# A change to a kernel

A Trainium2 kernel in raw Bass. Each change is traced through the code before it is run; then its result is given, and at the end why.

## The inputs

From the reference program:

~~~python
D_MODEL = 1024
BATCH = 1
SEQ = 256
DEPTH = 1
GRID_W = 64
CTX_LEN = 256
EPS = 1e-6
RET_HEADS = 4
RET_QK_DIM = 128
RET_V_DIM = 256
RET_QK_WIDTH = RET_HEADS * RET_QK_DIM
RET_V_WIDTH = RET_HEADS * RET_V_DIM
RET_CHUNK = 128
ROPE_BASE = 10000.0
HY_WIDTH = 512
HY_SHORT = 3
HY_POS_DIM = 33
HY_BANDS = (HY_POS_DIM - 1) // 2
HY_FFN = 64
HY_DECAY_TARGET = 1e-2
HY_FAST_PCT = 0.3
HY_SLOW_PCT = 1.5
N_GROUPS = 4
EXPERTS_PER_GROUP = 8
N_EXPERTS = N_GROUPS * EXPERTS_PER_GROUP
TOP_K = 2
EXPERT_HIDDEN = 512
MOE_BLOCK = 128
IN_WIDTH = 2 * RET_QK_WIDTH + 2 * RET_V_WIDTH + 3 * HY_WIDTH + 2 * D_MODEL
IN_SPLITS = (RET_QK_WIDTH, 2 * RET_QK_WIDTH, 2 * RET_QK_WIDTH + RET_V_WIDTH, 2 * RET_QK_WIDTH + 2 * RET_V_WIDTH, 2 * RET_QK_WIDTH + 2 * RET_V_WIDTH + 3 * HY_WIDTH, 2 * RET_QK_WIDTH + 2 * RET_V_WIDTH + 3 * HY_WIDTH + D_MODEL)
DEPTH_2 = 2
GROUP_W = D_MODEL // N_GROUPS
HEAD_DIM = 64
N_HEADS = GROUP_W // HEAD_DIM
NA_WIN_ROWS = 8
NA_WIN_COLS = 16
def setup_inputs(seed=0):
    out = dict(first_inputs(seed))
    for name, value in second_inputs(seed + 1).items():
        if name != "x":
            out[name + "_2"] = value
    return out
def setup_inputs(seed=0):
    import zlib
    import numpy as np
    out = dict(_drawn_inputs(seed))
    spreads = {}
    factors = {'norm1_g': 3.118,
     'norm2_g': 2.702,
     'b_in': 4.908,
     'hy_conv_b': 6.227,
     'hy_ffn_b1': 8.0,
     'hy_ffn_freq': 7.681,
     'hy_ffn_b2': 8.0,
     'router_group_b': 8.0,
     'router_expert_b': 7.102,
     'norm1_g_2': 8.0,
     'norm2_g_2': 4.669,
     'na_rpb_2': 59.807,
     'sgu_ln_g_2': 8.0,
     'sgu_ln_b_2': 8.0,
     'sgu_b_2': 8.0,
     'diff_lq1_2': 8.0,
     'diff_lk1_2': 8.0,
     'diff_lq2_2': 8.0,
     'diff_lk2_2': 8.0,
     'diff_subln_g_2': 64.0,
     'final_g_2': 9.064}
    for name, (base, spread) in spreads.items():
        noise = np.random.default_rng([zlib.crc32(name.encode()), seed]).standard_normal(out[name].shape)
        drawn = base * np.exp(spread * noise) if base else spread * noise
        out[name] = jnp.asarray(drawn.astype(out[name].dtype))
    for name, factor in factors.items():
        out[name] = (out[name] * factor).astype(out[name].dtype)
    return out
~~~

## The kernel

This version passes the check below. Parts that the changes do not touch are left out, as marked.

~~~python
from contextlib import ExitStack, contextmanager
import math
import numpy as np
import concourse.bass as bass
from concourse import mybir
F32 = mybir.dt.float32
ALU = mybir.AluOpType
ACT = mybir.ActivationFunctionType
AX_X = mybir.AxisListType.X
P = 128
D = 1024
DT = D // P
T = 256
TT = T // P
# ... lines 15 to 24 left out
HY_FFN = 64
GROUPS = 4
PER_GROUP = 8
EXPERTS = GROUPS * PER_GROUP
# ... lines 29 to 31 left out
QUAD = 4
QUADS = EXPERTS // QUAD
IN_W = 2 * QK_W + 2 * V_W + 3 * HY + 2 * D
LAYERS = 2
# ... lines 36 to 55 left out
def offsets(table):
    out, at = {}, 0
# ... lines 58 to 61 left out
def build(nc, a, out):
    ctx = ExitStack()
    with ctx:
        def sem(name):
            return ctx.enter_context(nc.semaphore(name))
        def sb(name, shape, scope=ctx):
            return scope.enter_context(nc.sbuf_tensor(name, shape, F32))
        bank = [ctx.enter_context(nc.psum_tensor(f"bank{i}", [P, 512], F32)) for i in range(8)]
# ... lines 70 to 74 left out
        chunks = []
# ... lines 76 to 79 left out
        at = {}
# ... lines 81 to 108 left out
        def expert_piece(q, m, n):
            return a[EXPERT_W[m]][q, n].rearrange("p (x c) -> p x c", x=QUAD)
# ... lines 111 to 114 left out
        ctx_views.update({(CTX_FF1 + j // 2, j % 2): wide("w_ff1_2", j, 0, n=GW) for j in range(16)})
# ... lines 116 to 131 stand in the diff
                     ("x", 4), ("x", 0)]]
# ... lines 133 to 173 left out
        def load_ahead(sp, last, upto=None):
            while issued[0] < (len(chunks) if upto is None else upto):
                c = issued[0]
                if before_it[c] and before_it[c][-1] > last:
                    break
                for b in before_it[c]:
                    if b not in settled:
                        sp.wait_ge(*freed[b])
                sp.dma_start(chunk_tile(c, chunks[c].shape[2]), chunks[c]).then_inc(slot_loaded[slot_of[c]], 16)
                issued[0] += 1
# ... lines 184 to 188 left out
        def S(name):
            if name not in sems:
                if spare:
                    sems[name] = spare.pop()
                else:
                    sems[name] = sem(f"signal{made[0]}")
                    made[0] += 1
                counts[name] = 0
            return sems[name]
        @contextmanager
        def stage():
# ... lines 200 to 209 left out
            for name in [n for n in sems if not n.endswith("_order")]:
                retired.append(sems.pop(name))
# ... lines 212 to 233 left out
        hT = sb("hT", [P, DT, 2 * T])
        tmp = sb("tmp", [P, DT, 2 * T])
        conds = sb("conds", [P, DT, 4])
        cond_pair = sb("cond_pair", [P, 2, DT, 32])
# ... lines 238 to 240 left out
        mods = [sb(f"mod{i}", [P, 48, 2]) for i in range(1 + LAYERS)]
        mod = mods[0]
# ... lines 243 to 248 stand in the diff
            return base[:, o:o + (w if n is None else n)]
        def col(name, i=0, n=1):
            return cols[:, col_at[name][0] + i:col_at[name][0] + i + n]
        class Modulations:
            def __init__(self, jobs, sums, turned, part, ident, tag="ada"):
# ... lines 254 to 260 stand in the diff
                if c >= self.depth:
                    pe.wait_ge(S(self.parted), c - self.depth + 1)
                for k in range(DT):
                    for j in range(4):
                        mm = pe.matmul(self.sums[c % self.depth][32 * j:32 * j + 32, 0:P], cond_pair[:, pair, k, :],
# ... lines 266 to 274 stand in the diff
                if c >= self.depth:
                    pe.wait_ge(S(self.added), c - self.depth + 1)
                pe.transpose(self.turned[c % self.depth][:, 0:P], self.part[c % self.depth][:, 0:P], self.ident)\
                    .then_inc(S(self.turns), 1)
            def act(self, act, c):
                act.wait_ge(S(self.chunk), c + 1)
                if c >= self.depth:
                    act.wait_ge(S(self.turns), c - self.depth + 1)
# ... lines 283 to 291 stand in the diff
            first_chunk = at[name][0]
            where = at[name] if isinstance(at[name], list) else [first_chunk + n for n in range(4)]
            return [(where[n], mod[:, 4 * (first + n):4 * (first + n) + 4, :], pair) for n in range(4)]
# ... lines 295 to 308 left out
        xs, cs = slice(0, T), slice(T, 2 * T)
        with ExitStack() as b1:
# ... lines 311 to 333 left out
            with ExitStack() as br:
# ... lines 335 to 338 left out
                with ExitStack() as qkv:
# ... lines 340 to 346 left out
                    turns = scratch[0:HY_FFN, 2 * T:3 * T]
# ... lines 348 to 426 left out
                    with stage() as block:
# ... lines 428 to 513 left out
                        def _(dve):
# ... lines 515 to 555 left out
                                all_of(dve, *[nc.vector.tensor_scalar(D_of(h), two_tiles(E1("after")), log_g[:, h:h + 1], None,
                                                                      ALU.mult) for h in range(HEADS)])
# ... lines 558 to 618 left out
                            dve.wait_ge(S("ada_added"), len(ada_jobs))
                            add_ada_bias(mods[0], 4 * ADA0, 48, col("ada_b", 4 * ADA0, 48 - 4 * ADA0))
                        @block.scalar
                        def _(act):
# ... lines 623 to 637 left out
                            act.dma_start(conds[:, :, :], a["conds"]).then_inc(S("conds_loaded"), 16)
# ... lines 639 to 704 left out
                    ZS = V[:, TT + 1, :].rearrange("p (f c) -> p f c", f=2)
# ... lines 706 to 712 stand in the diff
                        @block.tensor
                        def _(pe):
# ... lines 715 to 788 left out
                            wait_chunk(pe, at["hy_o"][0])
# ... lines 790 to 801 left out
                            for i in range(DT):
                                c = at["ret_o"][0] + i // 4
                                if i % 4 == 0:
# ... lines 805 to 810 stand in the diff
                                    mm = pe.matmul(bank[i % 4][:, 0:T], w[:, k, (i % 4) * P:(i % 4 + 1) * P], oT[:, k, :],
# ... lines 812 to 815 left out
                            for i in range(DT):
# ... lines 817 to 829 left out
                                if i == 3:
# ... lines 831 to 847 stand in the diff
                            tt, stt = nc.vector.tensor_tensor, nc.vector.scalar_tensor_tensor
                            def add_out(i):
                                dve.wait_ge(S("out_tile"), i + 1)
                                stt(out=xT[:, i, :], in0=bank[i % 4][:, 0:T], scalar=mods[0][:, 16 + i, 0:1], in1=xT[:, i, :],
                                    op0=ALU.mult, op1=ALU.add).then_inc(S("out_added"), 1)
                            def add_square(n):
# ... lines 854 to 856 left out
                                tt(tmp[:, n, cs], tmp[:, n - 1, cs], tmp[:, n, cs], ALU.add).then_inc(S("x_sq_added"), 1)
# ... lines 858 to 910 left out
                            for i in range(DT):
# ... lines 912 to 914 left out
                                if i in (1, 4):
# ... lines 916 to 922 stand in the diff
                            for i in range(DT):
                                dve.wait_ge(S("mix_tile"), DT + i + 1)
                                tt(gates[:, i, :], bank[i % 4][:, 0:T], gates[:, i, :], ALU.mult).then_inc(S("mix_out"), 1)
                                dve.wait_ge(S("mix_out"), DT + i + 1)
# ... lines 927 to 932 stand in the diff
                                    dve.wait_ge(S("ctx_sq_added"), j)
                                tt(tmp[:, 0:m, xs], tmp[:, 0:m, xs], tmp[:, m:2 * m, xs], ALU.add)\
# ... lines 935 to 940 left out
                            for k in range(DT):
# ... lines 942 to 945 left out
                                if k == 7:
# ... lines 947 to 954 stand in the diff
                                                         scale=log_g[:, d * HEADS + h:d * HEADS + h + 1])\
                                        .then_inc(S("q_row"), 1)
                            for t in range(TT):
                                act.wait_ge(S("z_turned"), t + 1)
                                nc.scalar.copy(zt[:, t, :], bank[4 + t][:, :]).then_inc(S("zt_ready"), 1)
                            ada.act(act, 0)
                            for n in range(2 * HEADS):
# ... lines 962 to 964 left out
                                nc.scalar.copy(ST[:, n, :], bank[4 + n % 2][:, 0:VD]).then_inc(S("state_out"), 1)
                            ada.act(act, 1)
                            for n in range(4):
                                act.wait_ge(S("z_spec"), n + 1)
                                nc.scalar.copy((ZR, ZR, ZS, ZS)[n][:, n % 2, :], bank[n][:, :]).then_inc(S("z_spec_out"), 1)
# ... lines 970 to 977 left out
                            for h in range(HEADS):
# ... lines 979 to 982 left out
                                nc.scalar.copy(src, bank[h][:, :].rearrange("p (a t) -> p a t", a=2)).then_inc(S("ret_out"), 1)
# ... lines 984 to 996 left out
                            for i in range(4):
                                act.wait_ge(S("out_added"), i + 1)
                                nc.scalar.activation(tmp[:, i, cs], xT[:, i, :], ACT.Square).then_inc(S("x_sq"), 1)
# ... lines 1000 to 1002 left out
                            for k in range(DT):
                                act.wait_ge(S("ctx_unit"), k + 1)
                                nc.scalar.activation(hT[:, k, cs], hT[:, k, cs], ACT.Identity, bias=mods[1][:, k, 1:2])
                                if k % 2 == 1:
# ... lines 1007 to 1012 stand in the diff
        with ExitStack() as b2:
# ... lines 1014 to 1023 left out
            flag = sb("flag", [P, 1], b2)
            flag_i = b2.enter_context(nc.sbuf_tensor("flag_i", [P, 1], mybir.dt.int32))
# ... lines 1026 to 1042 left out
            def K(name):
                if name not in kept:
                    kept[name] = sem("ctx_" + name)
                return kept[name]
# ... lines 1047 to 1085 left out
            def ctx_pe(pe, g, i):
# ... lines 1087 to 1158 left out
            def ctx_act(act, g, i):
                if g < CTX_IN + 4:
                    n = 4 * (g + 1) + i
                    if n < OUT_TILE:
                        section, j = 2 * (g + 1) + i // 2, i % 2
                        act.wait_ge(K("tile"), n + 1)
                        p = ctx_bank(n)[:, 0:T]
                        if section == 0:
                            ins = nc.scalar.copy(aT_c[:, j, :], p)
                        elif section == 1:
                            ins = nc.scalar.activation(naq_c[:, j, :], p, ACT.Copy, scale=-HD ** -0.5)
                        elif section == 2:
                            ins = nc.scalar.copy(nak[:, j, cs], p)
                        elif section == 3:
                            ins = nc.scalar.copy(nav[:, 2 + j, :], p)
                        elif section == 4:
                            ins = nc.scalar.activation(su_c[:, j, :], p, ACT.Gelu_apprx_tanh)
                        elif section == 5:
                            ins = nc.scalar.activation(sv_c[:, j, :], p, ACT.Gelu_apprx_tanh)
                        elif section == 6:
                            ins = nc.scalar.activation(dfq_c[:, j, :], p, ACT.Copy, scale=-DQ ** -0.5)
                        elif section == 7:
                            ins = nc.scalar.copy(dfk[:, j, cs], p)
                        else:
                            ins = nc.scalar.copy(dfv[:, 2 + j, :], p)
                        ins.then_inc(K("evac_s"), 1)
                    if g == 0 and i == 1:
                        act.wait_ge(K("lam_sums"), 1)
                        nc.scalar.activation(lam_sum[:, :], lam_sum[:, :], ACT.Exp).then_inc(K("lam_exp"), 1)
                    if g == 2 and i == 1:
                        act.wait_ge(K("var"), 1)
                        nc.scalar.activation(lnst_c[:, :, 1:2], lnst_c[:, :, 1:2], ACT.Sqrt, bias=eps[:, 0:1],
                                             scale=1.0 / GW).then_inc(K("std"), 1)
                    if g == 2 and i == 3:
                        for j in range(2):
                            act.wait_ge(K("cdft"), j + 1)
                            nc.scalar.copy(yT_c[:, j, :], bank[4 + j][:, 0:T]).then_inc(K("four"), 1)
                elif 0 <= 4 * g + i - CTX_OUT < DT:
                    n = 4 * g + i - CTX_OUT
                    act.wait_ge(K("evac_v"), n + 1)
                    nc.scalar.activation(sq_c[:, n, :], cT[:, n, :], ACT.Square).then_inc(K("n2_sq"), 1)
                elif CTX_FF1 <= g < CTX_FF2:
                    n = 4 * (g - CTX_FF1) + i
                    act.wait_ge(K("tile"), FF1_TILE + n + 1)
                    nc.scalar.activation(ff_c(n), ctx_bank(FF1_TILE + n)[:, 0:T], ACT.Relu).then_inc(K("evac_s"), 1)
# ... lines 1204 to 1322 left out
            def attend_act(act, s):
                if s < UNITS:
                    if s >= 2:
                        act.wait_ge(K("turn"), s - 1)
# ... lines 1327 to 1336 left out
                if 2 <= s < UNITS + 2:
                    kind, h, t = unit(s - 2)
                    act.wait_ge(K("turn"), s - 1)
# ... lines 1340 to 1400 left out
            with ExitStack() as s:
                h_tok = sb("h_tok", [P, TT, D], s)
                pick = sb("pick", [P, TT, EXPERTS * CAP], s)
                spread = sb("spread", [P, QUADS, T], s)
                rowsT = sb("rowsT", [P, DT, NS], s)
                hid = sb("moe_hidden", [P, HIDDEN], s)
                hidT = hid[:, :].rearrange("p (h c) -> p h c", h=HT)
# ... lines 1408 to 1414 stand in the diff
                    return slots[:, at:at + n].rearrange("p (t c) -> p t c", t=TT)
                L = scratch(0, TT, GROUPS + EXPERTS)
                small = scratch(72, TT, 16)
                wide4 = [scratch(104 + 8 * i, TT, GROUPS) for i in range(3)]
# ... lines 1419 to 1421 left out
                logits = tmp[0:GROUPS + EXPERTS, 4, 0:T]
# ... lines 1423 to 1434 left out
                OVER = 1 + 2 * HT
# ... lines 1436 to 1443 stand in the diff
                    return {1: (0, 1), 3: (2, 3)}.get(i, ())
                with stage() as block:
                    @block.tensor
                    def _(pe):
# ... lines 1448 to 1459 left out
                        def up_piece(q, m, n):
                            for k in range(2):
                                c = expert_chunk[q, m, n, k]
                                wait_chunk(pe, c)
                                w = chunk_tile(c, HIDDEN)
                                for x in range(QUAD):
                                    mm = pe.matmul(up[m][x * CAP:(x + 1) * CAP, :],
                                                   rowsT[:, 2 * n + k, x * CAP:(x + 1) * CAP], w[:, x, :],
                                                   start=n == k == 0, stop=n == 3 and k == 1)
                                mm.then_inc(S("moe_up"), 1)
                                freed[c] = (S("moe_up"), 16 * q + 8 * m + 2 * n + k + 1)
                        def turn(q):
                            pe.wait_ge(S("moe_hid"), q + 1)
                            for h in range(HT):
                                mm = pe.transpose(up[0][:, h * NS:(h + 1) * NS], hid[:, h * P:(h + 1) * P], ident)
                            mm.then_inc(S("moe_turn"), 1)
# ... lines 1476 to 1485 left out
                        def scatter(q, half_d):
                            if half_d == 0:
                                pe.wait_ge(S("moe_y"), 2 * q + 2)
                                pe.wait_ge(S("moe_rows"), 2 * min(q + 1, QUADS - 1) + 2)
                            for k in range(4 * half_d, 4 * half_d + 4):
                                if k >= 4 and k % 2 == 0:
                                    pe.wait_ge(S("moe_added"), DT * q + k - 2)
                                mm = pe.matmul(side[(k // 2) % 2][:, (k % 2) * T:(k % 2 + 1) * T], yb[:, k * P:(k + 1) * P],
                                               spread[:, q, :], start=True, stop=True)
                                if k % 2 == 1:
# ... lines 1496 to 1525 stand in the diff
                        pe.matmul(bank[4][:, 32:64], C0("before"), chosen[:, 1, :], start=False, stop=True)
# ... lines 1527 to 1535 stand in the diff
                                pe.wait_ge(S("spread_out"), n - 1)
                            for j in range(2):
                                for t in range(TT):
# ... lines 1539 to 1548 stand in the diff
                                               skip_group_check=True)
                            mm.then_inc(S("over_pe"), 1)
                            with pe.Fori(0, EXPERTS) as e:
# ... lines 1552 to 1555 left out
                                with pe.Fori(0, HT) as h:
# ... lines 1557 to 1566 left out
                                                       over_hid, start=False, stop=True, skip_group_check=True)
# ... lines 1568 to 1574 stand in the diff
                                    scatter(q - 1, i)
                                if q == QUADS and i == 2:
# ... lines 1577 to 1587 stand in the diff
                                break
                            for i in range(4):
                                ctx_pe(pe, 3 * q + 1, i)
# ... lines 1591 to 1606 left out
                        pe.wait_ge(S("moe_added"), DT * QUADS)
                        tail.pe(pe, 0)
                    @block.sync
                    def _(sp):
                        sp.dma_start(rows2[:, :], a["rows2"].to_broadcast([P, n_rows2])).then_inc(K("tables"), 16)
                        sp.dma_start(c2[:, :], a["const2"]).then_inc(K("tables"), 16)
                        for h in range(2):
                            sp.dma_start(sgu_b[h * HD:(h + 1) * HD, :, :, :],
                                         a["sgu_b"][h:h + 1].to_broadcast([HD, LAYERS, 2, P])).then_inc(K("tables"), 16)
                        sp.dma_start(sgu_w[:, :, :, :], a["sgu_wT"]).then_inc(K("tables"), 16)
                        tail.load(sp)
                    @block.scalar
                    def _(act):
# ... lines 1620 to 1646 stand in the diff
                            nc.scalar.copy(spread[:, 2 * n:2 * n + 2, :],
                                           bank[4 + n % 2][:, :].rearrange("p (j t) -> p j t", j=2)).then_inc(S("spread_out"), 1)
                        with if_over(act):
                            with act.Fori(0, QUADS) as q:
                                with act.Fori(0, QUAD) as x:
                                    with act.Fori(0, HT) as h:
# ... lines 1653 to 1660 left out
                                        act.wait_ge(S("over_pe"), (q * QUAD + x) * OVER + h * 2 + 3)
# ... lines 1662 to 1667 stand in the diff
                                if q == QUADS and i == 0:
                                    act.wait_ge(S("small_gains"), 1)
                                    nc.scalar.activation(root_ready, eps_squared, ACT.Sqrt)
                                if q == QUADS and i < 2:
                                    for k in range(4 * i, 4 * i + 4):
                                        act.wait_ge(S("moe_added"), DT * (QUADS - 1) + k + 1)
# ... lines 1674 to 1685 left out
                            for i in range(4):
                                ctx_act(act, 3 * q + 2, i)
                                if i == 0:
                                    act.wait_ge(S("moe_turn"), q + 1)
                                    nc.scalar.copy(hidT, four(up[0])).then_inc(S("moe_hidT"), 1)
# ... lines 1691 to 1695 left out
                            nc.scalar.copy(yb[:, 0:512], up[1][:, :]).then_inc(S("moe_y"), 1)
# ... lines 1697 to 1707 left out
                    def _(dve):
                        def rows(q):
                            dve.wait_ge(S("moe_gather"), 2 * q + 2)
                            nc.vector.tensor_copy(rowsT[:, 4:8, :], four(side[1])).then_inc(S("moe_rows"), 1)
# ... lines 1712 to 1733 left out
                        for k in range(DT):
                            nc.vector.scalar_tensor_tensor(out=hT[:, k, xs], in0=xT[:, k, :], scalar=gain[:, k, 0:1],
                                                           in1=rstd[:, xs], op0=ALU.mult, op1=ALU.mult)\
                                .then_inc(S("n2_unit"), 1)
# ... lines 1738 to 1754 stand in the diff
                        do(ts(U, one1, -2e30, None, ALU.mult))
                        do(tt(E, E, U, ALU.add))
# ... lines 1757 to 1763 stand in the diff
                        dve.wait_ge(S("ranked"), 1)
# ... lines 1765 to 1776 left out
                        do(tt(one1, one1, w32(sc(7)), ALU.mult))
# ... lines 1778 to 1784 stand in the diff
                            for t in range(TT):
                                e = slice(h * EXPERTS // 2, (h + 1) * EXPERTS // 2)
                                part = lambda x: x[:, t, :].rearrange("p (e c) -> p e c", c=CAP)[:, e, :]
# ... lines 1788 to 1794 stand in the diff
                            dve.wait_ge(S("spread_turned"), QUADS // 2)
                            nc.vector.memset(zeros, 0.0).then_inc(S("over_dve"), 1)
                            with dve.Fori(0, EXPERTS) as e:
# ... lines 1798 to 1805 left out
                            dve.wait_ge(S("over_pe"), EXPERTS * OVER + 1)
# ... lines 1807 to 1811 left out
                            dve.wait_ge(S("over_dve"), EXPERTS * OVER + 1 + DT)
                        rows(0)
                        for q in range(QUADS + 1):
                            if q == QUADS:
                                g3 = col("final_norm_g", 0, 8)
                                dve.wait_ge(S("moe_up"), 16 * QUADS)
# ... lines 1818 to 1870 left out
                            nc.vector.tensor_copy(yb[:, 512:1024], up[0][:, :]).then_inc(S("moe_y"), 1)
# ... lines 1872 to 1874 left out
            W = sb("second_work", [P, FT, T], second)
# ... lines 1876 to 1883 left out
            ada_part = [W[:, i, :] for i in (30, 31)]
# ... lines 1885 to 1906 left out
            def turned(u):
# ... lines 1908 to 2432 left out
def constants():
    f64 = np.float64
    f32 = np.float32
    ident = np.eye(P, dtype=f32)
# ... lines 2437 to 2497 left out
def kernel(**inputs):
# ... lines 2499 to 2521 left out
    arrays = {
        "xT": tokens_last(x["x"]), "ctxT": tokens_last(x["ctx"]),
        "conds": np.stack([v.reshape(DT, P).T for v in (x["c"], x["c_ctx"], x["c_2"], x["c_ctx_2"])], -1),
# ... lines 2525 to 2536 stand in the diff
        "expert_w1": up_pieces(x["expert_w1"][0]), "expert_w3": up_pieces(x["expert_w3"][0]),
        "expert_w2": x["expert_w2"][0].reshape(QUADS, QUAD, HT, P, 2, D // 2).transpose(0, 2, 4, 3, 1, 5)
                     .reshape(QUADS, 2 * HT, P, SLOT),
# ... lines 2540 to 2549 left out
~~~

## The check

Each version is built for the chip and then run in the instruction-level simulator with its race detector on. The run must end, and the outputs must be finite and agree with the reference within bounds. A version can fail by a data race, a semaphore race, a deadlock, NaN or inf, wrong values, a read of memory that it has not written, or a refusal by the build. The simulator fills memory that was never written with NaN and refuses most reads of bytes that still belong to an earlier tile.

## Change 1, to the kernel above

~~~diff
--- before.py
+++ after.py
@@ -116,16 +116,19 @@
         ctx_views.update({(CTX_FF2 + j, b): ff2_half(0, j, b) for j in range(8) for b in range(2)})
         ctx_chunk = {(-1, b): at["ada2_router_beside"][b] for b in range(2)}
         expert_chunk = {}
+        def plan_pieces(g, pieces):
+            for n in pieces:
+                for k in range(2):
+                    expert_chunk[g // 3, g % 3, n, k] = len(chunks)
+                    chunks.append(expert_piece(g // 3, g % 3, 2 * n + k))
+        plan_pieces(0, (0, 1))
         for g in range(CTX_END):
             for b in range(2):
                 if (g, b) in ctx_views:
                     ctx_chunk[g, b] = len(chunks)
                     chunks.append(ctx_views[g, b])
                 if g < 3 * QUADS:
-                    for n in range(2 * b, 2 * b + 2):
-                        for k in range(2):
-                            expert_chunk[g // 3, g % 3, n, k] = len(chunks)
-                            chunks.append(expert_piece(g // 3, g % 3, 2 * n + k))
+                    plan_pieces(g, (2 + b,) if g == 0 else (2 * b, 2 * b + 1))
         expert_end = len(chunks)
         IN_ORDER = [[("x", n) for n in (6, 7, 1, 2, 3, 5, 8, 4, 0)],
                     [("c", 7), ("c", 2), ("x", 6), ("x", 7), ("x", 1), ("x", 2), ("x", 3), ("c", 3), ("x", 5), ("x", 8), ("c", 8),
@@ -243,6 +246,7 @@
         gain = sb("gain", [P, DT, 2])
         base = sb("base", [P, n_base])
         router_b = sb("router_b", [P, GROUPS + EXPERTS])
+        router_g, router_e = conds, cond_pair[:, 0, :, :]
         ident = base[:, 0:P]
         def C0(name, n=None):
             o, w = base_at[name]
@@ -254,7 +258,7 @@
                 self.jobs, self.sums, self.turned, self.part, self.ident = jobs, sums, turned, part, ident
                 self.parted, self.chunk, self.turns, self.added = [tag + s for s in ("_part", "_chunk", "_turned", "_added")]
                 self.depth = len(sums)
-            def pe(self, pe, c):
+            def pe(self, pe, c, turns=True):
                 chunk, _, pair = self.jobs[c]
                 wait_chunk(pe, chunk)
                 w = chunk_tile(chunk, NCOLS)
@@ -266,9 +270,9 @@
                                        w[:, k, j * P:(j + 1) * P], start=k == 0, stop=k == DT - 1)
                 mm.then_inc(S(self.chunk), 1)
                 freed[chunk] = (S(self.chunk), c + 1)
-                if c >= 1:
+                if c >= 1 and turns:
                     self.turn(pe, c - 1)
-                if c == len(self.jobs) - 1:
+                if c == len(self.jobs) - 1 and turns:
                     self.turn(pe, c)
             def turn(self, pe, c):
                 pe.wait_ge(S(self.parted), c + 1)
@@ -283,9 +287,11 @@
                 nc.scalar.copy(self.part[c % self.depth][:, 0:P], self.sums[c % self.depth][:, 0:P]).then_inc(S(self.parted), 1)
             def dve(self, dve, c):
                 for n in ([c - 1] if c >= 1 else []) + ([c] if c == len(self.jobs) - 1 else []):
-                    dve.wait_ge(S(self.turns), n + 1)
-                    pairs = self.turned[n % self.depth][:, 0:P].rearrange("p (j c) -> p j c", j=4)[:, :, 0:2]
-                    nc.vector.tensor_copy(self.jobs[n][1], pairs).then_inc(S(self.added), 1)
+                    self.pairs(dve, n)
+            def pairs(self, dve, n):
+                dve.wait_ge(S(self.turns), n + 1)
+                pairs = self.turned[n % self.depth][:, 0:P].rearrange("p (j c) -> p j c", j=4)[:, :, 0:2]
+                nc.vector.tensor_copy(self.jobs[n][1], pairs).then_inc(S(self.added), 1)
             def load(self, sp):
                 load_ahead(sp, self.jobs[-1][0])
         def four_of(name, mod, first, pair):
@@ -706,7 +712,8 @@
                     cross = Dm[:, 0:HEADS, :].rearrange("p (f b) t -> p f (b t)", f=2)
                     mixed = hT[:, :, xs]
                     of_head = lambda h: (qT if h < 2 else kT)[:, 2 * (h % 2):2 * (h % 2) + 2, :]
-                    ada = Modulations([(c, mods[1][:, 4 * n:4 * n + 4, :], 1) for n, c in enumerate(at["ada2_mix"])],
+                    ada = Modulations([(c, mods[1][:, 4 * n:4 * n + 4, :], 1)
+                                       for n, c in enumerate(at["ada2_mix"] + at["ada2_router"][0:1])],
                                       bank[6:7], bank[7:8], [rows[:, 2 * HY:2 * HY + 512]], ident)
                     MIX = 2 * DT
                     with stage() as block:
@@ -805,6 +812,8 @@
                                     wait_chunk(pe, c)
                                 pe.wait_ge(S("mix_out"), DT + i - 3)
                                 w = chunk_tile(c, NCOLS)
+                                if i == 2:
+                                    ada.turn(pe, 7)
                                 for k in range(DT):
                                     if i == 0 and k % 2 == 0:
                                         pe.wait_ge(S("ret_ready"), k // 2 + 1)
@@ -831,17 +840,20 @@
                                     pe.wait_ge(S("ctx_sq_added"), 3)
                                     pe.matmul(bank[4][:, 0:T], ones[:, :], tmp[:, 0, xs], start=True, stop=True)\
                                         .then_inc(S("ctx_sum"), 1)
+                            ada.pe(pe, 8, turns=False)
                             pe.wait_ge(S("x_sq_added"), DT - 2)
                             pe.matmul(bank[5][:, 0:T], ones[:, :], tmp[:, DT - 2, cs], start=True, stop=False)
                             pe.wait_ge(S("x_sq"), DT)
                             pe.matmul(bank[5][:, 0:T], ones[:, :], tmp[:, DT - 1, cs], start=False, stop=True)\
                                 .then_inc(S("x_sum"), 1)
+                            ada.turn(pe, 8)
+                            pe.wait_ge(S("router_loaded"), 32)
                         @block.sync
                         def _(sp):
                             load_ahead(sp, at["ret_o"][0] + 1)
                             sp.wait_ge(S("mix_tile"), MIX)
                             sp.dma_start(cT[:, :, :], a["ctx2T"]).then_inc(S("ctx_loaded"), 16)
-                            load_ahead(sp, at["out"][0] + 1)
+                            load_ahead(sp, at["ada2_router"][0])
                         @block.vector
                         def _(dve):
                             do = in_turn(dve, "dve_order")
@@ -916,7 +928,7 @@
                                     read_out(2 + i // 4)
                             ada.dve(dve, 6)
                             ada.dve(dve, 7)
-                            dve.wait_ge(S("ada_added"), 8)
+                            dve.wait_ge(S("ada_added"), 4)
                             do(add_ada_bias(mods[1], 0, 16, col("ada_b_2", 0, 16)))
                             gain_of(mods[1], 8, col("norm1_g_2", 0, 8), 1)
                             gain_of(mods[0], 32, col("norm2_g", 0, 8), 0)
@@ -927,6 +939,7 @@
                                 tt(mixed[:, i, :], gates[:, i, :], gates[:, DT + i, :], ALU.add).then_inc(S("mixed"), 1)
                             add_out(0)
                             add_out(1)
+                            ada.pairs(dve, 7)
                             dve.wait_ge(S("ctx_sq"), 2)
                             for j, m in enumerate((4, 2, 1)):
                                 if j:
@@ -947,8 +960,11 @@
                                     add_square(6)
                                 stt(out=hT[:, k, cs], in0=cT[:, k, :], scalar=gain[:, k, 1:2], in1=rstd[:, cs],
                                     op0=ALU.mult, op1=ALU.mult).then_inc(S("ctx_unit"), 1)
+                            ada.pairs(dve, 8)
                         @block.scalar
                         def _(act):
+                            act.dma_start(router_g[:, :, :], a["router_g"]).then_inc(S("router_loaded"), 16)
+                            act.dma_start(router_e, a["router_e"]).then_inc(S("router_loaded"), 16)
                             for d, (dst, table) in enumerate(((qF, "to_here"), (qB, "to_end"))):
                                 for h in range(HEADS):
                                     nc.scalar.activation(dst[:, h, :], C1(table), ACT.Exp,
@@ -1007,6 +1023,7 @@
                                     i = 4 + k // 2
                                     act.wait_ge(S("out_added"), i + 1)
                                     nc.scalar.activation(tmp[:, i, cs], xT[:, i, :], ACT.Square).then_inc(S("x_sq"), 1)
+                            ada.act(act, 8)
                             act.wait_ge(S("x_sum"), 1)
                             nc.scalar.activation(rstd[:, xs], bank[5][:, 0:T], ACT.Sqrt, bias=eps[:, 0:1], scale=1.0 / D)
             mid.close()
@@ -1408,7 +1425,6 @@
                 yb = sb("yb", [P, D], s)
                 up = bank[0:2]
                 side = bank[2:4]
-                router = yb[:, 0:DT * (GROUPS + EXPERTS)].rearrange("p (k n) -> p k n", n=GROUPS + EXPERTS)
                 slots = rowsT[:, :, :].rearrange("p k c -> p (k c)")
                 def scratch(at, *shape):
                     n = math.prod(shape)
@@ -1436,8 +1452,10 @@
                 def if_over(eng):
                     eng.wait_ge(S("flag_ready"), 1)
                     return eng.If(eng.value_load(flag_i[0:1, 0:1], min_val=0, max_val=1) > 0)
-                ada = Modulations(four_of("ada2_router", mods[1], 8, 1), bank[2:4], bank[4:6], [tmp[:, 0, :], tmp[:, 1, :]],
-                                  ident)
+                ada = Modulations([(c, mods[1][:, 36 + 4 * n:40 + 4 * n, :], 1) for n, c in enumerate(at["ada2_router"][1:4])],
+                                  bank[2:4], bank[4:6], [tmp[:, 0, :], tmp[:, 1, :]], ident)
+                tok_bank = [bank[3], bank[2], bank[0], bank[1]]
+                logits_t = bank[4][:, 256:256 + TT * (GROUPS + EXPERTS)].rearrange("p (t n) -> p t n", t=TT)
                 def four(b):
                     return b[:, :].rearrange("p (k c) -> p k c", k=4)
                 def pieces_after(i):
@@ -1496,30 +1514,32 @@
                                     mm.then_inc(S("moe_scatter"), 1)
                         ada.pe(pe, 0)
                         ada.pe(pe, 1)
-                        pe.wait_ge(S("router_loaded"), 16)
+                        ada.pe(pe, 2, turns=False)
+                        ada.turn(pe, 1)
                         for k in range(DT):
                             pe.wait_ge(S("h"), k + 1)
-                            mm = pe.matmul(bank[0][0:GROUPS + EXPERTS, 0:T], router[:, k, :], hT[:, k, xs], start=k == 0,
-                                           stop=k == DT - 1)
+                            pe.matmul(bank[0][0:EXPERTS, 0:T], router_e[:, k, :], hT[:, k, xs], start=k == 0, stop=k == DT - 1)
+                            mm = pe.matmul(bank[0][EXPERTS:EXPERTS + GROUPS, 0:T], router_g[:, k, :], hT[:, k, xs],
+                                           start=k == 0, stop=k == DT - 1)
                         mm.then_inc(S("logits"), 1)
-                        ada.pe(pe, 2)
-                        pe.wait_ge(S("logits_out"), 1)
-                        for t in range(TT):
-                            mm = pe.transpose(bank[1][:, t * 36:(t + 1) * 36], logits[:, t * P:(t + 1) * P], ident[0:36, 0:36])
-                        mm.then_inc(S("logits_turned"), 1)
-                        ada.pe(pe, 3)
                         for n in range(4):
                             t, h = divmod(n, 2)
-                            if n == 1:
-                                pe.wait_ge(S("logits_read"), TT)
-                            if n >= 2:
-                                pe.wait_ge(S("ada_part"), 4)
+                            if n < 2:
+                                pe.wait_ge(S("ada_part"), 2 + n)
+                            if n == 2:
+                                pe.wait_ge(S("logits_out"), 1)
+                                pe.wait_ge(S("ada_added"), 1)
+                                for i in range(TT):
+                                    mm = pe.transpose(logits_t[:, i, :], logits[:, i * P:(i + 1) * P], ident[0:36, 0:36])
+                                mm.then_inc(S("logits_turned"), 1)
                             for j in range(4):
-                                mm = pe.transpose(bank[n][:, j * P:(j + 1) * P], hT[:, 4 * h + j, t * P:(t + 1) * P], ident)
+                                mm = pe.transpose(tok_bank[n][:, j * P:(j + 1) * P], hT[:, 4 * h + j, t * P:(t + 1) * P], ident)
                             mm.then_inc(S("tok_turned"), 1)
+                        ada.turn(pe, 2)
                         for n in range(2):
                             ctx_pe(pe, -1, n)
-                        pe.wait_ge(S("ada_added"), 4)
+                        pe.wait_ge(S("tok_out"), 4)
+                        pe.wait_ge(S("ada_added"), 3)
                         pe.wait_ge(S("chosen"), 1)
                         pe.matmul(bank[4][:, 0:32], C0("before"), chosen[:, 0, :], start=True, stop=True)
                         pe.matmul(bank[4][:, 32:64], ones[:, :], chosen[:, 0, :], start=True, stop=False)
@@ -1527,9 +1547,9 @@
                         pe.matmul(bank[4][:, 64:96], ones[:, :], chosen[:, 0, :], start=True, stop=False)
                         pe.matmul(bank[4][:, 64:96], ones[:, :], chosen[:, 1, :], start=False, stop=True)\
                             .then_inc(S("ranked"), 1)
-                        for n in range(2, 4):
-                            ctx_pe(pe, -1, n)
-                        pe.wait_ge(S("flagged"), 1)
+                        ctx_pe(pe, -1, 2)
+                        pe.wait_ge(S("flag_ready"), 1)
+                        flagged = pe.value_load(flag_i[0:1, 0:1], min_val=0, max_val=1)
                         for n in range(QUADS // 2):
                             pe.wait_ge(S("picked"), n // 2 + 1)
                             if n >= 2:
@@ -1539,10 +1559,8 @@
                                     mm = pe.transpose(bank[4 + n % 2][:, j * T + t * P:j * T + (t + 1) * P],
                                                       picked_w[:, t, (2 * n + j) * NS:(2 * n + j + 1) * NS], ident)
                             mm.then_inc(S("spread_turned"), 1)
-                        pe.wait_ge(S("tok_out"), 4)
-                        pe.wait_ge(S("spread_out"), QUADS // 2)
-                        pe.wait_ge(K("tables"), 80)
-                        with if_over(pe):
+                        with pe.If(flagged > 0):
+                            pe.wait_ge(S("spread_out"), QUADS // 2)
                             pe.wait_ge(S("over_dve"), 1)
                             for b in range(4):
                                 mm = pe.matmul(bank[b][:, :], zeros[:, 0:P], zeros[:, :], start=True, stop=True,
@@ -1568,7 +1586,14 @@
                                     mm.then_inc(S("over_pe"), 1)
                             pe.wait_ge(S("over_dve"), EXPERTS * OVER + 1 + DT)
                         gather(0)
+                        pe.wait_ge(S("spread_out"), QUADS // 2)
+                        pe.wait_ge(K("tables"), 80)
+                        ctx_pe(pe, -1, 3)
                         for q in range(QUADS + 1):
+                            if q == 0:
+                                pe.wait_ge(S("moe_rows"), 2)
+                                up_piece(0, 0, 0)
+                                up_piece(0, 0, 1)
                             for i in range(4):
                                 ctx_pe(pe, 3 * q, i)
                                 if q >= 1 and i < 2:
@@ -1577,11 +1602,10 @@
                                     pe.wait_ge(S("x_weighted"), 1)
                                     pe.matmul(up[0][:, 0:T], ones[:, :], weighted, start=True, stop=True).then_inc(S("x_sum"), 1)
                                 if q < QUADS:
-                                    if i == 1:
+                                    if i == 1 and q >= 1:
                                         pe.wait_ge(S("moe_rows"), 2 * q + 2)
-                                        if q >= 1:
-                                            pe.wait_ge(S("moe_y"), 2 * q)
-                                    for n in pieces_after(i):
+                                        pe.wait_ge(S("moe_y"), 2 * q)
+                                    for n in pieces_after(i) if q >= 1 else {1: (2,), 3: (3,)}.get(i, ()):
                                         up_piece(q, 0, n)
                                         ctx_pe_beside(pe, 3 * q, n)
                             if q == QUADS:
@@ -1620,27 +1644,25 @@
                         def rows(q):
                             act.wait_ge(S("moe_gather"), 2 * q + 1)
                             nc.scalar.copy(rowsT[:, 0:4, :], four(side[0])).then_inc(S("moe_rows"), 1)
-                        act.dma_start(router[:, :, :], a["router_w"]).then_inc(S("router_loaded"), 16)
                         do = in_turn(act, "act_order")
                         for k in range(DT):
                             act.wait_ge(S("n2_unit"), k + 1)
                             nc.scalar.activation(hT[:, k, xs], hT[:, k, xs], ACT.Identity, bias=mods[0][:, 24 + k, 0:1])\
                                 .then_inc(S("h"), 1)
-                        ada.act(act, 0)
-                        ada.act(act, 1)
+                            if k in (1, 4):
+                                ada.act(act, k // 3)
+                        ada.act(act, 2)
                         act.wait_ge(S("logits"), 1)
                         nc.scalar.copy(logits, bank[0][0:GROUPS + EXPERTS, 0:T]).then_inc(S("logits_out"), 1)
-                        ada.act(act, 2)
+                        for n in range(4):
+                            act.wait_ge(S("tok_turned"), n + 1)
+                            nc.scalar.copy(h_tok[:, n // 2, (n % 2) * 512:(n % 2 + 1) * 512], tok_bank[n][:, :])\
+                                .then_inc(S("tok_out"), 1)
                         act.wait_ge(S("group_shifted"), 1)
                         do(nc.scalar.activation(wide4[2], wide4[0], ACT.Exp), "group_exp")
-                        ada.act(act, 3)
-                        for n in range(4):
-                            act.wait_ge(S("tok_turned"), n + 1)
-                            nc.scalar.copy(h_tok[:, n // 2, (n % 2) * 512:(n % 2 + 1) * 512], bank[n][:, :])\
-                                .then_inc(S("tok_out"), 1)
                         act.wait_ge(S("top_gap"), 1)
                         do(nc.scalar.activation(small[:, :, 6:7], small[:, :, 5:6], ACT.Exp), "gap_exp")
-                        for n in range(4):
+                        for n in range(3):
                             ctx_act(act, -1, n)
                         for n in range(QUADS // 2):
                             act.wait_ge(S("spread_turned"), n + 1)
@@ -1662,6 +1684,7 @@
                                         nc.scalar.copy(wrow, bank[4][:, 0:T]).then_inc(S("over_act"), 1)
                                         nc.scalar.activation(silu, bank[5][:, 0:T], ACT.Silu).then_inc(S("over_act"), 1)
                         rows(0)
+                        ctx_act(act, -1, 3)
                         for q in range(QUADS + 1):
                             for i in range(4):
                                 ctx_act(act, 3 * q, i)
@@ -1738,17 +1761,16 @@
                         ada.dve(dve, 1)
                         dve.wait_ge(S("logits_turned"), 1)
                         for t in range(TT):
-                            do(tt(L[:, t, :], bank[1][:, t * 36:(t + 1) * 36], router_b[:, :], ALU.add), "logits_read")
-                        g = L[:, :, 0:GROUPS]
+                            do(tt(L[:, t, :], logits_t[:, t, :], router_b[:, :], ALU.add))
+                        g = L[:, :, EXPERTS:EXPERTS + GROUPS]
                         first_where_max(g, sc(0), sc(1), wide4[1], wide4[2], GROUPS, w4)
                         do(tt(wide4[0], g, w4(sc(0)), ALU.subtract), "group_shifted")
-                        ada.dve(dve, 2)
                         one1, one2, E, U = wide32
                         for t in range(TT):
                             do(nc.vector.tensor_copy(U[:, t, :].rearrange("p (g e) -> p g e", g=GROUPS),
                                                      wide4[1][:, t, :].rearrange("p (g a) -> p g a", a=1)
                                                      .to_broadcast([P, GROUPS, PER_GROUP])))
-                        do(tt(E, L[:, :, GROUPS:GROUPS + EXPERTS], U, ALU.mult))
+                        do(tt(E, L[:, :, 0:EXPERTS], U, ALU.mult))
                         do(ts(U, U, 1e30, -1e30, ALU.mult, ALU.add))
                         do(tt(E, E, U, ALU.add))
                         first_where_max(E, sc(3), sc(1), one1, U, EXPERTS, w32)
@@ -1757,7 +1779,7 @@
                         first_where_max(E, sc(4), sc(1), one2, U, EXPERTS, w32)
                         do(tt(chosen[:, :, :], one1, one2, ALU.add), "chosen")
                         do(tt(sc(5), sc(4), sc(3), ALU.subtract), "top_gap")
-                        ada.dve(dve, 3)
+                        ada.dve(dve, 2)
                         dve.wait_ge(S("group_exp"), 1)
                         do(reduce(sc(2), wide4[2], AX_X, ALU.add))
                         do(nc.vector.reciprocal(sc(2), sc(2)))
@@ -1778,7 +1800,7 @@
                         do(tt(one2, one2, w32(sc(8)), ALU.mult))
                         do(tt(weight[:, :, :], one1, one2, ALU.add))
                         do(ts(over[:, :, :], rank, float(CAP), None, ALU.is_ge))
-                        do(nc.vector.tensor_reduce(flag[:, :], bank[4][:, 64:96], AX_X, ALU.max), "flagged")
+                        do(nc.vector.tensor_reduce(flag[:, :], bank[4][:, 64:96], AX_X, ALU.max))
                         do(ts(flag[:, :], flag[:, :], float(CAP), None, ALU.is_gt))
                         do(nc.vector.tensor_copy(flag_i[:, :], flag[:, :]), "flag_ready")
                         for h in range(2):
@@ -1788,7 +1810,7 @@
                                 i = tt(part(picked_w), part(pick), per_e(weight[:, t, :])[:, e, :], ALU.mult)
                             i.then_inc(S("picked"), 1)
                         do(tt(over[:, :, :], over[:, :, :], weight[:, :, :], ALU.mult))
-                        dve.wait_ge(S("ada_added"), 4)
+                        dve.wait_ge(S("ada_added"), 3)
                         do(add_ada_bias(mods[1], 16, 48, col("ada_b_2", 16, 32)))
                         dve.wait_ge(K("tables"), 80)
                         with if_over(dve):
@@ -2525,12 +2547,12 @@
         "cols": np.concatenate([column(g[n]) for n, _ in COLS], 1),
         "rows": np.concatenate([r[n].reshape(1, -1) for n, _ in ROWS], 1),
         "rows2": np.concatenate([r2[n].reshape(1, -1) for n, _ in ROWS2], 1), "ctx2T": tokens_last(x["ctx_2"]),
-        "router_rows": np.concatenate([x["router_group_b"], x["router_expert_b"]], 1).reshape(1, -1),
+        "router_rows": np.concatenate([x["router_expert_b"], x["router_group_b"]], 1).reshape(1, -1),
         "base": base, "const1": const1, "early": early, "const2": const2, "feats": feats,
         "hy_w1": x["hy_ffn_w1"][0], "hy_w2": x["hy_ffn_w2"][0], "hy_w3": x["hy_ffn_w3"][0],
         "hy_vec": np.stack([x["hy_ffn_b1"][0], x["hy_ffn_freq"][0], x["hy_ffn_b2"][0]], -1),
-        "router_w": np.concatenate([x["router_group_w"][0], x["router_expert_w"][0]], 1)
-                      .reshape(DT, P, -1).transpose(1, 0, 2),
+        "router_g": x["router_group_w"][0].reshape(DT, P, -1).transpose(1, 0, 2),
+        "router_e": x["router_expert_w"][0].reshape(DT, P, -1).transpose(1, 0, 2),
         "rpb": rpb, "sgu_b": sgu_b, "sgu_wT": x["sgu_w_2"].transpose(3, 0, 1, 2),
         "ada_w": tiles(x["ada_w"][0], NCOLS), "w_in": tiles(x["w_in"][0], NCOLS), "ret_w_o": tiles(x["ret_w_o"][0], NCOLS),
         "hy_w_o": tiles(x["hy_w_o"][0], D), "w_out": tiles(x["w_out"][0], NCOLS),
~~~

### Trace

1. The hunks, in order.
- Chunk plan: `plan_pieces(0, (0, 1))` puts four expert chunks before the first ctx chunk of g=0.
- `router_g, router_e = conds, cond_pair[:, 0, :, :]` are new names for old SBUF.
- `Modulations.pe` gains `turns`, and `pairs` is split out of `dve`.
- Middle stage: the ada list grows to nine jobs (sums bank 6, turned bank 7). `turn(7)` moves into the ret_o loop, job 8 runs at the end, the wait on `ada_added` drops from 8 to 4, two router DMAs start on the scalar queue, and `load_ahead` takes `ada2_router[0]` as its `last`.
- MoE stage: three ada jobs (sums banks 2,3; turned banks 4,5). The logits come from two matmuls into bank 0. `tok_bank` is banks 3,2,0,1. `logits_t` is bank 4 columns 256:328.
- The `logits_read` and `flagged` signals are removed. The flag is loaded early on PE. `ctx_pe(-1,3)` and the first two expert pieces move.
- Host: expert bias and columns come before group ones, and the router arrays are split.

2. Do the new router operands fit and are they written in time? `conds` is [P,8,4], matching GROUPS=4. `cond_pair[:,0]` is [P,8,32], matching EXPERTS=32. Pair 0 fed layer 0, and the earlier stage ends with `dve.wait_ge(S("ada_added"), len(ada_jobs))`. The middle-stage jobs use pair 1. The two DMAs sum to 32 and PE waits `router_loaded` 32, the full count, before the stage ends.

3. Are the two logit matmuls legal in one bank? The expert output is partitions 0:32 and the group output 32:36, starting at column tiles 0 and 32. The Trainium skill's PSUM page scopes the start flag's clearing to bank × quadrant, so the two starts do not clear each other. Layout: rows 0..31 experts, 32..35 groups; `L[:, :, 0:EXPERTS]`, `g = L[:, :, EXPERTS:EXPERTS + GROUPS]` and the bias row all agree.

4. Middle-stage ada, depth 1. `pe(7)` now does only `turn(6)`. `turn(7)` waits part 8 and added 7; `ada.dve(dve, 7)` supplies the seventh. `pairs(7)` follows `add_out(1)` and gives added 8. `pe(8)` waits part 8; `act(8)` waits chunk 9 and turns 8; `turn(8)` waits part 9 and added 8; `pairs(8)` ends it. x_sum is issued before `turn(8)` and needs no part of job 8. The placement of `pe(7)` and `act(7)` is left out, but the old `turn(7)` needed both no later than the new one does. No cycle.

5. Is `ada_added` 4 enough there? The bias covers mods[1] columns 0:16, which jobs 0..3 write. Columns 16:48 get their bias in the MoE stage. Job 8 writes 32:36 and the new list writes 36:48, so nothing is skipped.

6. MoE-stage start. PE: `pe(0)`; `pe(1)` with `turn(0)` into bank 4; `pe(2)` into bank 2 after part 1; `turn(1)` into bank 5 after part 2. Scalar: at k=1 part job 0, at k=4 part job 1, later job 2 after turns 1. The n2_unit stream does not depend on PE, so this runs through.

7. Token transposes. n=0 writes bank 3 after part 2 (scalar has read bank 3). n=1 writes bank 2 after part 3. n=2 writes bank 0 after `logits_out`. n=3 writes bank 1, which nothing earlier in this stage uses. All four are ordered.

8. Bank 4, going in. The logit transposes wait `pe.wait_ge(S("ada_added"), 1)`, so the vector engine has finished reading `turned[0]` in bank 4. That direction is closed.

9. Bank 4, going out. What orders the vector reads `tt(L[:, t, :], logits_t[:, t, :], router_b...)` with the next PE write of bank 4? After `logits_turned` PE runs the four transposes of n=2, the four of n=3, then `ada.turn(pe, 2)`. Job 2 has `c % depth` = 0, so it writes bank 4 columns 0:128 on all partitions. Its waits are part ≥ 3 and added ≥ 2-2+1 = 1. Part 3 came from scalar before it even waited for `logits`. Added 1 was given by `ada.dve(dve, 1)`, which the vector engine issues before it waits `logits_turned`.

10. Could another wait cover it? The old `pe.wait_ge(S("logits_read"), TT)` is removed, and its name is gone from the vector ops. Between the logit transposes and `turn(2)` PE passes no wait on anything the vector engine signals after the reads. The next such waits, `ada_added` 3 and `chosen`, come after `turn(2)`. So a vector read of bank 4 and a TensorE write of bank 4 have no order between them.

11. Do disjoint columns save it? The PSUM page says any two of these engines on one bank × quadrant collide even at different addresses, and that guarding must be by bank × quadrant, not by address. Reads cover 256:328 and the write 0:128, all four quadrants. Eight transposes lie between, so overlap in time is unlikely, but that is timing and not an order.

12. Ranking and spread. `ranked` waits added 3 and `tok_out` 4. `flag_ready` follows the flag reduction on the vector queue, so the spread transposes into bank 4 come after that read. The early `value_load` sits after `flag_ready`. Inside the If, `spread_out` is waited before the overflow path; outside it, the same wait precedes `ctx_pe(-1, 3)`. `gather(0)` uses banks 2,3, covered by `tok_out`.

13. Expert pieces. Plan: pieces 0,1, ctx(0,0), piece 2, ctx(0,1), piece 3. PE consumes them as 0,1 before i=0, then 2 at i=1 and 3 at i=3. These agree. Scalar does `rows(0)` before `ctx_act(-1,3)`, so `moe_rows` 2 is reachable. `ctx_pe_beside(pe, 0, 0)` and `(…, 0, 1)` are no longer called; that body is left out, so no finding rests on it.

14. Forecast: no deadlock and no layout error appears in the printed lines. The one fault is the unordered PE write of `turn(2)` in bank 4 against the vector reads of `logits_t`. A detector that asks for bank-level order should report it; one that looks only at bytes or actual overlap would let it pass. The first failure is expected as a data race on bank 4.

Verdict before the run: it fails with a data race (chance of passing: 33 in 100).

### Result

The version failed with a data race.

~~~text
PsumBankConflict: PSUM bank conflict (core 0): DVE READ(bank4) and the earlier PE WRITE(bank4) both use PSUM bank 4, partitions 0-31, and nothing orders them: the earlier instruction is PE instruction #1541 and engine DVE is only synchronized with PE instructions through #1532.
Prior Instruction I-2951 :  PE Matmult wait:S[signal46]>=1 out=[dt.float32@bank4_set:[[512, 128], [1, 128]]] in=[dt.float32@base_set:[[288, 128], [1, 128]], dt.float32@tmp_set:[[4096, 128], [1, 128]]] start_tensor_calc=True stop_tensor_calc=True is_transpose=True tile_size=(128, 128) tile_position=(0, 0)  update:S[signal51]++1
Current Instruction I-6329 : DVE TensorTensor wait:S[signal45]>=1 out=[dt.float32@rowsT_set:[[1024, 128], [1, 36]]] in=[dt.float32@bank4_set+256:[[512, 128], [1, 36]], dt.float32@router_b_set:[[36, 128], [1, 36]]] op=AluOpType.add  update:S[dve_order]++1
~~~

## Trying a fix

Steps 9 and 10 found this fault. `I-2951`, PE #1541, is job 2's transpose in `ada.turn(pe, 2)`; `I-6329` is the `logits_t` read. #1532 plus eight token transposes and this one gives #1541. This repair counts both reads before `turn(2)`.

~~~diff
--- before.py
+++ after.py
@@ -1536,4 +1536,5 @@
                                 mm = pe.transpose(tok_bank[n][:, j * P:(j + 1) * P], hT[:, 4 * h + j, t * P:(t + 1) * P], ident)
                             mm.then_inc(S("tok_turned"), 1)
+                        pe.wait_ge(S("logits_read"), TT)
                         ada.turn(pe, 2)
                         for n in range(2):
@@ -1762,5 +1763,5 @@
                         dve.wait_ge(S("logits_turned"), 1)
                         for t in range(TT):
-                            do(tt(L[:, t, :], logits_t[:, t, :], router_b[:, :], ALU.add))
+                            do(tt(L[:, t, :], logits_t[:, t, :], router_b[:, :], ALU.add), "logits_read")
                         g = L[:, :, EXPERTS:EXPERTS + GROUPS]
                         first_where_max(g, sc(0), sc(1), wide4[1], wide4[2], GROUPS, w4)
~~~

Both vector reads raise `logits_read`, and PE waits for `TT`, which is 2, before it writes bank 4. The reads need only `logits_turned` and job 0's copy, both supplied earlier, so no cycle arises. The change removed two signals and one returns, so the semaphore total should fit. The remaining risk is a second fault in the moved `ctx_pe(pe, -1, 3)`, the early expert pieces or left-out code. Chance of passing: 80 in 100.

The patched version passed the check.

The pass confirms that counting both vector reads before `turn(2)` closes the bank 4 conflict; it does not test each moved line alone, and the patched version was not run on a chip. The body of `in_turn` is left out; that its second argument names the signal raised is taken from the kernel before the change, where the reads carried the same name and PE waited for the same count. The patch cures the fault with an order the program needs. PE can no longer issue `turn(2)` and the context work behind it during the reads. The rest of the change stays, and the printed lines show no other place to mend.

## Why change 1 failed

The rule that decides the case is that two engines need an order between their accesses to one PSUM bank in the same 32-partition quadrant, whichever columns they touch. It comes from the message and from the Trainium skill's PSUM page: such pairs collide even at disjoint columns, giving status 1004 and possibly wrong reads. Before the change, the turned logits had bank 1, behind the `logits_read` wait. A chip would be harmed when the two overlap in time; not run.

The trace in hindsight. The forecast was right. Step 9 decided it, step 10 added the removed `logits_read`, and step 11 took the bank, not the columns, as the unit. The result settles the doubt in steps 11 and 14: the checker objects despite disjoint columns. The patched version passed, so no second fault that this check reports was hidden behind the first. Some bodies are left out: step 13 rested no finding on `ctx_pe_beside`, step 12 took the banks of `gather` without its body, step 4 did not see where `pe(7)` stands, and step 2 left the earlier readers of `conds` unseen.

To carry over. When a small result is packed into free columns of a PSUM bank that rotates between engines, check that every later TensorE write to that bank, in a 32-partition quadrant that the other engine reads, is ordered after that engine's last read, whichever columns are used. The order may come from one wait or from a chain of waits.
